# A change to a kernel

A Trainium2 kernel in raw Bass. Each change is traced through the code before it is run; then its result is given, and at the end why.

## The inputs

From the reference program:

~~~python
D_MODEL = 1024
BATCH = 1
SEQ = 512
DEPTH = 2
N_A = DEPTH // 2
N_B = DEPTH - N_A
POOL_WINDOWS = (2, 4, 8, 16)
N_GROUPS = len(POOL_WINDOWS)
GROUP_DIM = D_MODEL // N_GROUPS
N_HEADS = 8
HEAD_DIM = D_MODEL // (2 * N_HEADS)
V_DIM = 2 * HEAD_DIM
QK_WIDTH = N_HEADS * 2 * HEAD_DIM
V_WIDTH = N_HEADS * V_DIM
D_FF = 4 * D_MODEL
N_BUCKETS = 32
MAX_DISTANCE = 128
Q_BLOCK = 128
EPS = 1e-6
kernel_name = "yoco_pool_diffattn_hybrid"
_drawn_inputs = setup_inputs
def setup_inputs(seed: int = 0) -> dict:
    key = jax.random.key(seed)
    ks = jax.random.split(key, 24)
    f = jnp.float32
    nrm = lambda k, shape, sc: jax.random.normal(k, shape, f) * sc
    return {
        "x": nrm(ks[0], (BATCH, SEQ, D_MODEL), 1.0),
        "norm_mix": 1.0 + nrm(ks[1], (DEPTH, D_MODEL), 0.05),
        "norm_mlp": 1.0 + nrm(ks[2], (DEPTH, D_MODEL), 0.05),
        "pool_w": nrm(ks[3], (N_A, N_GROUPS, GROUP_DIM, GROUP_DIM), GROUP_DIM ** -0.5),
        "pool_scale": 1.0 + nrm(ks[4], (N_A, D_MODEL), 0.05),
        "kv_norm": 1.0 + nrm(ks[5], (D_MODEL,), 0.05),
        "w_kv": nrm(ks[6], (D_MODEL, QK_WIDTH + V_WIDTH), D_MODEL ** -0.5),
        "k_norm": 1.0 + nrm(ks[7], (HEAD_DIM,), 0.05),
        "rel_bias": nrm(ks[8], (N_BUCKETS, N_HEADS), 0.5),
        "w_q": nrm(ks[9], (N_B, D_MODEL, QK_WIDTH), D_MODEL ** -0.5),
        "q_norm": 1.0 + nrm(ks[10], (N_B, HEAD_DIM), 0.05),
        "lam_q1": nrm(ks[11], (N_B, HEAD_DIM), 0.1),
        "lam_k1": nrm(ks[12], (N_B, HEAD_DIM), 0.1),
        "lam_q2": nrm(ks[13], (N_B, HEAD_DIM), 0.1),
        "lam_k2": nrm(ks[14], (N_B, HEAD_DIM), 0.1),
        "subln": 1.0 + nrm(ks[15], (N_B, V_DIM), 0.05),
        "w_o": nrm(ks[16], (N_B, V_WIDTH, D_MODEL), V_WIDTH ** -0.5),
        "w_mlp_in": nrm(ks[17], (DEPTH, D_MODEL, D_FF), D_MODEL ** -0.5),
        "w_mlp_out": nrm(ks[18], (DEPTH, D_FF, D_MODEL), D_FF ** -0.5),
    }
def setup_inputs(seed=0):
    import zlib
    import numpy as np
    out = dict(_drawn_inputs(seed))
    spreads = {}
    factors = {'k_norm': 5.429,
     'q_norm': 5.02,
     'lam_k1': 3.189,
     'lam_q2': 3.628,
     'lam_k2': 5.322,
     'subln': 3.271}
    for name, (base, spread) in spreads.items():
        noise = np.random.default_rng([zlib.crc32(name.encode()), seed]).standard_normal(out[name].shape)
        drawn = base * np.exp(spread * noise) if base else spread * noise
        out[name] = __import__('jax').numpy.asarray(drawn.astype(out[name].dtype))
    for name, factor in factors.items():
        out[name] = (out[name] * factor).astype(out[name].dtype)
    return out
~~~

## The kernel

This version passes the check below. Parts that the changes do not touch are left out, as marked.

~~~python
import math
import numpy as np
import concourse.bass as bass
from concourse import mybir
from contextlib import ExitStack
D = 1024
S = 512
P = 128
KC = D // P
TT = S // P
WINDOWS = (2, 4, 8, 16)
G = len(WINDOWS)
GD = D // G
H = 8
HD = D // (2 * H)
FF = 4 * D
NB = 32
MAXD = 128
EPS = 1e-6
LAMBDA_INIT = 0.8 - 0.6 * math.exp(-0.3)
MASKED = -3.0e38
REL = 640
BAND = P + max(WINDOWS) - 1
UNIT = 2048
U_POOL = 0
U_MLP = (1, 53)
U_HEAD = 33
U_WO = 49
UNITS = 85
NF = 2
HALF_CHUNKS = FF // P // 2
C_MIX, C_MLP, C_PSCALE, C_KV, C_QN, C_KN, C_SUB = 0, 16, 32, 40, 48, 49, 50
N_PARAM = 51
def distance_buckets():
    rel = np.arange(S - 1, -1, -1)
    exact = NB // 2
    nf = np.maximum(rel, 1).astype(np.float32)
    large = exact + (np.log(nf / np.float32(exact)) / np.float32(math.log(MAXD / exact)) * np.float32(NB - exact)).astype(np.int32)
    bucket = np.where(rel < exact, rel, np.minimum(large, NB - 1))
    return (np.arange(NB)[:, None] == bucket[None, :]).astype(np.float32)
def pooling_bands():
    bands = np.zeros((P, 2, G, BAND), np.float32)
    for g, w in enumerate(WINDOWS):
        for p in range(P):
            for n in range(p, min(p + w, BAND)):
                bands[p, 0, g, n] = np.float32(1) / np.float32(min(w, n + 1))
                bands[p, 1, g, n] = np.float32(1) / np.float32(w)
            bands[p, :, g, p] -= np.float32(1)
    return bands
def build_program(nc, x, norm_mix, norm_mlp, pool_w, pool_scale, kv_norm, w_kv, k_norm, rel_bias,
# ... lines 51 to 53 left out
    ALU, ACT = mybir.AluOpType, mybir.ActivationFunctionType
    ctx = ExitStack()
    with ctx:
        def sb(name, shape, dt=F32):
            return ctx.enter_context(nc.sbuf_tensor(name, shape, dt))
        def sem(name):
            return ctx.enter_context(nc.semaphore(name))
# ... lines 61 to 66 left out
        a_high_buf = sb("a_high_buf", [P, HALF_CHUNKS, S], F32R)
        a_low_buf = sb("a_low_buf", [P, HALF_CHUNKS, S], F32R)
# ... lines 69 to 80 left out
        tok_rstd = sb("tok_rstd", [P, TT])
# ... lines 82 to 98 left out
        def region(at, n):
            return work[:, at:at + n]
# ... lines 101 to 114 left out
        x_tok = region(0, TT * D).rearrange("p (i d) -> p i d", i=TT)
        h_tok = region(4096, TT * D).rearrange("p (i d) -> p i d", i=TT)
# ... lines 117 to 123 left out
        def p1(i):
            return p1_all[:, P1_AT[i]:P1_AT[i] + P * (i + 1)]
        m_high_buf, m_low_buf = a_high_buf[:, KC:2 * KC, :], a_low_buf[:, KC:2 * KC, :]
        ACT_CHUNKS, DVE_CHUNKS = (4, 5, 6, 7, 0), (1, 2, 3)
        k_hi, k_lo = a_high_buf[:, 8, :], a_low_buf[:, 8, :]
        q_hi, q_lo = [a_high_buf[:, 9 + c, :] for c in range(2)], [a_low_buf[:, 9 + c, :] for c in range(2)]
        v_hi, v_lo = a_high_buf[:, 11, :], a_low_buf[:, 11, :]
        w_o_high, w_o_low = a_high_buf[:, 0:KC, :], a_low_buf[:, 0:KC, :]
        AT_PLACE = [(0, 0), (1, 0), (2, 0), (1, 384)]
        AT_COLS = [512, 512, 256]
        bank = [ctx.enter_context(nc.psum_tensor(f"bank{i}", [P, S], F32)) for i in range(8)]
        O, I = bank[0:4], bank[4:8]
        scratch = nc.dram_tensor("bias_by_distance", (H, P, REL), F32, kind="Internal").ap()
        x_landed = [sem(f"x_landed{i}") for i in range(TT)]
        bands_landed = sem("bands_landed")
        params_landed = sem("params_landed")
        lam_landed = sem("lam_landed")
        bias_in_landed = sem("bias_in_landed")
        w_landed = [sem(f"w_landed{i}") for i in range(2)]
        bias_stored = sem("bias_stored")
        t_landed = sem("t_landed")
        out_stored = sem("out_stored")
        w_high = sem("w_high")
        w_low = sem("w_low")
        pool_low = sem("pool_low")
        w_used = sem("w_used")
        consts_ready = sem("consts_ready")
        const_steps = sem("const_steps")
        params_turned = sem("params_turned")
        params_ready = sem("params_ready")
        bias_done = sem("bias_done")
        bias_rows_ready = sem("bias_rows_ready")
        tok_sq = sem("tok_sq")
        tok_rooted = sem("tok_rooted")
        tok_inverse = sem("tok_inverse")
        h_tok_ready = sem("h_tok_ready")
        xt_done = sem("xt_done")
        xt_copied = sem("xt_copied")
        mix_done = sem("mix_done")
        pool_done = sem("pool_done")
        lam_dot = sem("lam_dot")
        lam_exp = sem("lam_exp")
        lam_ready = sem("lam_ready")
        x_ready = sem("x_ready")
        h_high = sem("h_high")
        h_low = sem("h_low")
        norm_sq = sem("norm_sq")
        norm_sum = sem("norm_sum")
        norm_stat = sem("norm_stat")
        norm_rooted = sem("norm_rooted")
        norm_inverse = sem("norm_inverse")
        norm_spread = sem("norm_spread")
# ... lines 176 to 210 left out
        at_done = sem("at_done")
        at_high = sem("at_high")
        at_low = sem("at_low")
        pv_done = sem("pv_done")
        o_copied = sem("o_copied")
        o_stat = sem("o_stat")
        o_stat_kept = sem("o_stat_kept")
        o_rooted = sem("o_rooted")
        o_inverse = sem("o_inverse")
        o_spread = sem("o_spread")
        o_turned = sem("o_turned")
        o_ready = sem("o_ready")
        y_turned = sem("y_turned")
        y_copied = [sem(f"y_copied{i}") for i in range(2)]
        y_added = sem("y_added")
        CONST_STEPS = 8
        X_POOL = len(DVE_CHUNKS)
        X_MLP, X_WO = (X_POOL + 8, X_POOL + 32), X_POOL + 24
        H_POOL, H_MLP, H_K, H_Q, H_O = 0, (8, 40), 16, 24, 32
        OUT_MLP, OUT_WO = (0, 18), 12
        NORM_MLP, NORM_KV = (0, 2), 1
        POOL_UNITS = [1] + [U_HEAD + 2 + 2 * h for h in range(H)] + [U_WO + 1]
        def landed(u0, i=0):
            count = 16 * (u0 // 2 + 1)
            if u0 % 2 and u0 >= U_WO:
                count += 16 * H + 16
            return count + 16 * i
        def head_landed(n):
            return 16 * (U_HEAD // 2) + 32 * (n + 1)
        pool_v = pool_w[0].rearrange("g (k p) n -> p g k n", p=P)
        wk_v = w_kv.rearrange("(k p) n -> p k n", p=P)
        wq_v = w_q[0].rearrange("(k p) n -> p k n", p=P)
        wo_v = w_o[0].rearrange("(k p) n -> p k n", p=P)
        win_v = [w_mlp_in[l].rearrange("(k p) n -> p k n", p=P) for l in range(2)]
        wout_v = [w_mlp_out[l].rearrange("(k p) n -> p k n", p=P) for l in range(2)]
        def tile3(t, k):
            return t[:, :].rearrange("p (k n) -> p k n", k=k)
        block = ctx.enter_context(nc.Block())
        @block.sync
        def _(sp):
            for i in range(TT):
                sp.dma_start(x_tok[:, i, :], x[0, i * P:(i + 1) * P, :]).then_inc(x_landed[i], 16)
            sp.dma_start(band_sb, bands).then_inc(bands_landed, 16)
            sp.dma_start(param_rows[0:16, :], norm_mix.rearrange("l (k p) -> (l k) p", p=P)).then_inc(params_landed, 16)
# ... lines 255 to 268 left out
            def slot_free(u):
                sp.wait_ge(w_low, u - 1)
            def load_in(l, u, s, column):
                slot_free(u)
                sp.dma_start(tile3(raw[s], KC), win_v[l][:, :, bass.ds(column, 2 * P)]).then_inc(w_landed[s], 16)
# ... lines 274 to 299 left out
            for f in range(NF):
                for q in range(2):
                    u = U_WO + 2 * f + q
                    slot_free(u)
                    if u == U_WO:
                        for b in range(2):
                            sp.dma_start(tile3(raw[1][:, b * 1024:(b + 1) * 1024], 2),
                                         wo_v[:, 2 * b:2 * b + 2, 0:S]).then_inc(w_landed[1], 16)
                    else:
                        sp.dma_start(tile3(raw[u % 2], 4), wo_v[:, 4 * q:4 * q + 4, f * S:(f + 1) * S])\
                          .then_inc(w_landed[u % 2], 16)
            load_mlp(1)
            for f in range(NF):
                for i in range(TT):
                    sp.wait_ge(y_added, 4 * f + i + 1)
                    sp.dma_start(out[0, i * P:(i + 1) * P, f * S:(f + 1) * S], out_sb[:, i, f * S:(f + 1) * S])\
                      .then_inc(out_stored, 16)
            sp.wait_ge(out_stored, 16 * NF * TT)
        @block.gpsimd
        def _(pool):
            steps = [0]
            def done(instruction):
                steps[0] += 1
                instruction.then_inc(const_steps, 1)
                pool.wait_ge(const_steps, steps[0])
            done(pool.memset(ident[:, :], 0.0))
            done(pool.affine_select(out=ident[:, :], in_=ident[:, :], compare_op=ALU.not_equal, fill=1.0, base=0,
                                    pattern=[[-1, P]], channel_multiplier=1))
            done(pool.memset(all_ones[:, :], 1.0))
            done(pool.memset(a_high_buf[:, 0, :].bitcast(F32), 0.0))
            done(pool.memset(all_halves[:, :], 0.5))
            done(pool.memset(group_ones[:, :], 0.0))
            done(pool.memset(group_ones[0:HD, 0:1], 1.0))
            done(pool.memset(group_ones[HD:P, 1:2], 1.0))
            pool.memset(eps[:, :], EPS).then_inc(consts_ready, 1)
            def split_low(u):
                pool.wait_ge(w_high, u + 1)
                pool.tensor_tensor(w_low_buf[u % 2][:, :], raw[u % 2][:, :], w_high_buf[u % 2][:, :].bitcast(F32), ALU.subtract)\
                    .then_inc(pool_low, 1)
            split_low(POOL_UNITS[0])
            pool.wait_ge(bias_rows_ready, 2)
            pool.dma_start(scratch, bias_rows[0:H, :].unsqueeze(1).to_broadcast([H, P, REL])).then_inc(bias_stored, 16)
            pool.wait_ge(bias_stored, 16)
            pool.wait_ge(w_used, U_HEAD)
            for q in (q_hi, q_lo):
                done(pool.memset(q[0][HD:P, :].bitcast(F32), 0.0))
                done(pool.memset(q[1][0:HD, :].bitcast(F32), 0.0))
            for h in range(H):
                if h:
                    pool.wait_ge(s_taken, 8 * h)
                pool.dma_start(bias_tile, bass.AP(tensor=scratch.tensor, offset=h * P * REL + P - 1, ap=[[REL - 1, P], [1, S]]))\
                    .then_inc(t_landed, 16)
                split_low(POOL_UNITS[1 + h])
            split_low(POOL_UNITS[1 + H])
        @block.scalar
        def _(act):
            def split_high(u, s, landed_count, cols=UNIT):
                act.wait_ge(w_landed[s], landed_count)
                if not isinstance(u, int) or u >= 2:
                    act.wait_ge(w_used, u - 1)
                act.activation(w_high_buf[s][:, 0:cols], raw[s][:, 0:cols], ACT.Copy).then_inc(w_high, 1)
            def input_high(dst, src, gain):
                act.activation(dst, src, ACT.Copy, scale=gain).then_inc(h_high, 1)
            def norm_squares(n, chunks=range(KC)):
                for c in chunks:
                    if c >= 3:
                        act.wait_ge(norm_sum, 7 * n + c - 2)
                    act.activation(ssum if c == 0 else ring[(c - 1) % 2], xT[:, c, :], ACT.Square).then_inc(norm_sq, 1)
            def norm_root_step(n):
                act.wait_ge(norm_stat, n + 1)
                act.activation(norm_root[:, :], O[3][:, 0:2 * TT], ACT.Sqrt, scale=1.0 / D, bias=eps[:, 0:1])\
                   .then_inc(norm_rooted, 1)
            def prep_x(h_base, x_base, dst, gain, chunks=range(KC)):
                for c in chunks:
                    act.wait_ge(x_ready, x_base + c + 1)
                    input_high(dst[:, c, :], xT[:, c, :], params[:, gain + c:gain + c + 1])
            def hidden(c, k):
                for j in range(2):
                    cc, kk = c + j, k + j
                    s = j
                    act.wait_ge(z_taken, cc + 1)
                    if not isinstance(cc, int) or cc >= 2:
                        act.wait_ge(a_low, cc - 1)
                    act.activation(sq_buf[s], relu_buf[s], ACT.Square).then_inc(z_squared, 1)
                    act.wait_ge(z_squared, cc + 1)
                    act.activation(a_high_buf[:, bass.ds(kk, 1), :] if not isinstance(kk, int) else a_high_buf[:, kk, :],
                                   sq_buf[s], ACT.Copy).then_inc(a_high, 1)
            def mlp(l):
                for half in range(2):
# ... lines 389 to 402 left out
                    for f in range(NF):
# ... lines 404 to 409 left out
                        elif half == 1 and f == 1:
                            for q in range(3):
                                split_high(u + q, (u + q) % 2, landed(u + q))
                                if l == 0 and q == 0:
                                    prep_x(H_K, X_MLP[0] + 8, h_high_buf, C_KV, range(4))
                                    norm_squares(NORM_KV, range(4))
                            if l == 0:
                                split_high(U_HEAD, 1, head_landed(0))
                        else:
                            with act.Fori(0, 2) as r:
                                for j in range(2):
                                    split_high(u + j + 2 * r, (u + j) % 2, landed(u + j, r))
            act.wait_ge(consts_ready, 1)
            act.activation(tok_root[:, 0:1], eps[:, :], ACT.Sqrt).then_inc(tok_sq, 1)
            for i in range(TT):
                act.wait_ge(x_landed[i], 16)
                act.activation(h_tok[:, i, :], x_tok[:, i, :], ACT.Square, accum_out=tok_ss[:, i:i + 1]).then_inc(tok_sq, 1)
            act.wait_ge(tok_sq, TT + 1)
            act.activation(tok_root[:, :], tok_ss[:, :], ACT.Sqrt, scale=1.0 / D, bias=eps[:, 0:1]).then_inc(tok_rooted, 1)
            act.wait_ge(xt_done, TT)
            for n, c in enumerate(ACT_CHUNKS):
                if n == TT:
                    act.wait_ge(params_turned, 1)
                    act.activation(params[:, :], I[0][:, 0:N_PARAM], ACT.Copy).then_inc(params_ready, 1)
                act.activation(xT[:, c, :], bank[c][:, :], ACT.Copy).then_inc(xt_copied, 1)
            split_high(0, 0, 16)
            act.wait_ge(params_ready, 1)
            for c in range(KC):
                act.wait_ge(mix_done, c + 1)
                input_high(m_high_buf[:, c, :], I[c % 4][:, :], params[:, C_MIX + c:C_MIX + c + 1])
                if c == 4:
                    split_high(1, 1, 16)
                if c == 6:
                    act.wait_ge(bias_done, 1)
                    act.activation(bias_rows[0:H, 0:S], O[0][0:H, :], ACT.Copy).then_inc(bias_rows_ready, 1)
            act.wait_ge(lam_dot, 2)
            act.activation(lam_exps[:, :], lam_dots[:, :], ACT.Exp).then_inc(lam_exp, 1)
            prep_x(H_MLP[0], X_POOL, h_high_buf, C_MLP)
            mlp(0)
            def project(n):
                act.wait_ge(kf_ready, n + 1)
                act.activation(ksq, kf, ACT.Square).then_inc(kq_sq, 1)
            def project_q(n):
                act.wait_ge(qf_ready, n + 1)
                act.activation(qsq, qf, ACT.Square).then_inc(kq_sq, 1)
            def kq_roots(n):
                act.wait_ge(kq_stat, n + 1)
                act.activation(kq_root_buf[:, :], I[3][:, 0:16], ACT.Sqrt, scale=1.0 / HD, bias=eps[:, 0:1]).then_inc(kq_rooted, 1)
            def kq_highs(n):
                act.wait_ge(kn_ready, n + 1)
                act.activation(k_hi, kf, ACT.Copy).then_inc(kq_high, 1)
                act.wait_ge(qn_ready, n + 1)
                for c in range(2):
                    r = slice(c * HD, (c + 1) * HD)
                    act.activation(q_hi[c][r, :], qf[r, :], ACT.Copy, scale=qk_gain[r, 0:1]).then_inc(kq_high, 1)
            def v_highs(n):
                act.wait_ge(v_turned, n + 1)
                act.activation(v_hi, I[2][:, :], ACT.Copy).then_inc(v_high, 1)
            def bring_table(f):
                act.activation(table_cell[:, :], eps[:, :], f).then_inc(table_in, 1)
            def exps(h, tiles=range(TT)):
                for i in tiles:
                    act.wait_ge(max_ready, 4 * h + i + 1)
                    for c in range(2):
                        t = p1(i) if c == 0 else p2_ring[i % 2][:, 0:P * (i + 1)]
                        act.activation(t, t, ACT.Exp, bias=neg_max[:, 2 * i + c:2 * i + c + 1],
                                       accum_out=row_sum[:, 2 * i + c:2 * i + c + 1]).then_inc(exp_done, 1)
            def at_highs(h):
                act.wait_ge(at_done, h + 1)
                for b in range(3):
                    act.activation(a_high_buf[:, 12 + b, 0:AT_COLS[b]], O[b][:, 0:AT_COLS[b]], ACT.Copy).then_inc(at_high, 1)
            def o_roots(m, src, kept=False):
                if kept:
                    act.wait_ge(o_stat_kept, 1)
                else:
                    act.wait_ge(o_stat, m + 1)
                act.activation(o_root_buf[:, :], src, ACT.Sqrt, scale=1.0 / HD, bias=eps[:, 0:1]).then_inc(o_rooted, 1)
            def o_copies(h):
                act.wait_ge(pv_done, h + 1)
                act.activation(of, O[3][:, :], ACT.Copy).then_inc(o_copied, 1)
                act.activation(osq, O[3][:, :], ACT.Square).then_inc(o_copied, 1)
            def o_high(k):
                act.wait_ge(o_ready, k + 1)
                input_high(w_o_high[:, k, :], o_all[:, k, :], sub_gain[:, 0:1])
            prep_x(H_K, X_MLP[0] + 8, h_high_buf, C_KV, range(4, KC))
            norm_squares(NORM_KV, range(4, KC))
            prep_x(H_Q, X_MLP[0] + 8, a_high_buf, C_MIX + KC, range(4))
            norm_root_step(NORM_KV)
            prep_x(H_Q, X_MLP[0] + 8, a_high_buf, C_MIX + KC, range(4, KC))
            split_high(U_HEAD + 1, 0, landed(U_HEAD + 1), 1024)
            project(0)
            project_q(0)
            split_high(U_HEAD + 2, 1, head_landed(1))
            kq_roots(0)
            bring_table(ACT.Exp)
            kq_highs(0)
            v_highs(0)
            def head(h, first):
                exps(h)
                bring_table(ACT.Sqrt)
                split_high(U_HEAD + 3 + 2 * h, 0, landed(U_HEAD + 3, h), 1024)
                project(h + 1)
                project_q(h + 1)
                at_highs(h)
                split_high(U_HEAD + 4 + 2 * h, 1, head_landed(h + 2))
                kq_roots(h + 1)
                if not first:
# ... lines 517 to 520 left out
                v_highs(h + 1)
            head(0, True)
            with act.Fori(1, H - 1) as h:
                head(h, False)
# ... lines 525 to 546 left out
            def copy_residual(f):
                for i in (0, 2):
                    act.wait_ge(y_turned, 4 * f + i + 1)
                    act.activation(out_sb[:, i, f * S:(f + 1) * S], I[i][:, :], ACT.Copy).then_inc(y_copied[0], 1)
            mlp(1)
        @block.vector
        def _(dve):
            def f32(t):
                return t.bitcast(F32)
            def split_low(u, s, cols=UNIT):
                dve.wait_ge(w_high, u + 1)
                dve.tensor_tensor(w_low_buf[s][:, 0:cols], raw[s][:, 0:cols], f32(w_high_buf[s][:, 0:cols]), ALU.subtract)\
                   .then_inc(w_low, 1)
            def pass_low(n):
                dve.wait_ge(pool_low, n + 1)
                dve.memset(pass_cell[:, :], 0.0).then_inc(w_low, 1)
            def input_low(dst, src, gain, high):
                dve.scalar_tensor_tensor(dst, src, gain, f32(high), ALU.mult, ALU.subtract).then_inc(h_low, 1)
            def prep_x(h_base, hi, lo, gain, chunks=range(KC)):
                for c in chunks:
                    dve.wait_ge(h_high, h_base + c + 1)
                    input_low(lo[:, c, :], xT[:, c, :], params[:, gain + c:gain + c + 1], hi[:, c, :])
            def norm_sums(n, chunks=range(1, KC)):
                for c in chunks:
                    dve.wait_ge(norm_sq, 8 * n + c + 1)
                    if c > 1:
                        dve.wait_ge(norm_sum, 7 * n + c - 1)
                    dve.tensor_tensor(ssum, ssum, ring[(c - 1) % 2], ALU.add).then_inc(norm_sum, 1)
            def norm_invert(n):
                dve.wait_ge(norm_rooted, n + 1)
                dve.reciprocal(norm_rstd[:, :], norm_root[:, :].rearrange("p (i b) -> p i b", b=2)[:, :, 0]).then_inc(norm_inverse, 1)
                dve.wait_ge(norm_inverse, n + 1)
                dve.tensor_copy(rexp.rearrange("p (i n) -> p i n", i=TT), norm_rstd[:, :].unsqueeze(2).to_broadcast([P, TT, P]))\
                   .then_inc(norm_spread, 1)
            def norm_keep(n):
                dve.wait_ge(norm_turned, n + 1)
                dve.tensor_copy(rstd_bc, O[2][:, :]).then_inc(rstd_ready, 1)
                dve.wait_ge(rstd_ready, n + 1)
# ... lines 585 to 599 left out
            def mlp(l):
                for half in range(2):
# ... lines 602 to 617 left out
                    for f in range(NF):
# ... lines 619 to 627 left out
                        elif half == 1 and f == 1:
                            for q in range(4):
                                split_low(u0 + 13 + q, (u0 + 13 + q) % 2)
                                if q == 0:
                                    dve.wait_ge(x_ready, X_MLP[0] + 12)
                                    prep_x(H_K, h_high_buf, h_low_buf, C_KV, range(4))
                                    norm_sums(NORM_KV, range(1, 4))
                        else:
                            with dve.Fori(0, 2) as r:
                                for j in range(2):
                                    u = u0 + 8 + 4 * f + 1 + j
                                    split_low(u + 2 * r, u % 2)
                        for m in range(4):
                            if m < 3:
                                dve.wait_ge(out_done, OUT_MLP[l] + 6 * half + 3 * f + m + 1)
                            else:
                                dve.wait_ge(w_used, u0 + 8 + 4 * f + 4)
                            if l == 1 and half == 1:
                                if m % 2 == 0:
                                    dve.wait_ge(y_copied[0], 2 * f + m // 2 + 1)
                                y = out_sb[:, m, f * S:(f + 1) * S]
                                dve.tensor_tensor(y, y, O[m][:, :], ALU.add).then_inc(y_added, 1)
                            else:
                                dve.tensor_tensor(xT[:, 4 * f + m, :], xT[:, 4 * f + m, :], O[m][:, :], ALU.add).then_inc(x_ready, 1)
            def copy_residual(f):
                for i in (1, 3):
                    dve.wait_ge(y_turned, 4 * f + i + 1)
                    dve.tensor_copy(out_sb[:, i, f * S:(f + 1) * S], I[i][:, :]).then_inc(y_copied[1], 1)
            dve.memset(bias_rows[0:H, S:REL], MASKED).then_inc(bias_rows_ready, 1)
            dve.wait_ge(tok_rooted, 1)
            dve.reciprocal(tok_rstd[:, :], tok_root[:, :]).then_inc(tok_inverse, 1)
            dve.wait_ge(tok_inverse, 1)
            for i in range(TT):
                dve.tensor_scalar(h_tok[:, i, :], x_tok[:, i, :], tok_rstd[:, i:i + 1], None, ALU.mult).then_inc(h_tok_ready, 1)
            dve.wait_ge(xt_done, TT)
            for c in DVE_CHUNKS:
                dve.tensor_copy(xT[:, c, :], bank[c][:, :]).then_inc(x_ready, 1)
            split_low(0, 0)
            dve.wait_ge(params_ready, 1)
            for c in range(KC):
                dve.wait_ge(h_high, H_POOL + c + 1)
                input_low(m_low_buf[:, c, :], I[c % 4][:, :], params[:, C_MIX + c:C_MIX + c + 1], m_high_buf[:, c, :])
                if c == 4:
                    dve.wait_ge(lam_landed, 64)
                    for b in range(2):
                        dve.tensor_tensor_reduce(out=lam_junk, in0=lam_sb[:, 2 * b, :], in1=lam_sb[:, 2 * b + 1, :], scale=1.0,
                                                 scalar=0.0, op0=ALU.mult, op1=ALU.add, accum_out=lam_dots[:, b:b + 1]).then_inc(lam_dot, 1)
                        dve.wait_ge(lam_dot, b + 1)
            pass_low(0)
            dve.tensor_scalar(qk_gain[:, :], params[:, C_QN:C_QN + 1], params[:, C_KN:C_KN + 1], HD ** -0.5, ALU.mult, ALU.mult)
            dve.tensor_scalar(sub_gain[:, :], params[:, C_SUB:C_SUB + 1], 1.0 - LAMBDA_INIT, None, ALU.mult).then_inc(params_ready, 1)
            dve.wait_ge(xt_copied, len(ACT_CHUNKS))
            for c in range(KC + 1):
                if c < KC:
                    if c < KC - 1:
                        dve.wait_ge(pool_done, c + 1)
                    else:
                        dve.wait_ge(w_used, 1)
                    dve.scalar_tensor_tensor(xT[:, c, :], O[c % 4][:, :], params[:, C_PSCALE + c:C_PSCALE + c + 1], xT[:, c, :],
# ... lines 687 to 695 left out
            def take_k(n):
                dve.wait_ge(k_proj, n + 1)
                dve.tensor_tensor(kf, I[0][:, :], rstd_bc, ALU.mult).then_inc(kf_ready, 1)
            def take_q(n):
                dve.wait_ge(w_used, U_HEAD + 1 + 2 * n)
                dve.tensor_tensor(qf, I[1][:, :], rstd_bc, ALU.mult).then_inc(qf_ready, 1)
            def take_v(n):
                dve.wait_ge(w_used, U_HEAD + 2 + 2 * n)
                dve.tensor_tensor(vf, I[2][:, :], rstd_bc, ALU.mult).then_inc(vf_ready, 1)
            def kq_inverses(n):
                dve.wait_ge(kq_rooted, n + 1)
                dve.reciprocal(kq_rstd_buf[:, :], kq_root_buf[:, :]).then_inc(kq_inverse, 1)
                dve.wait_ge(kq_inverse, n + 1)
                for b, (dst, s) in enumerate(((ksq, k_spread), (qsq, q_spread))):
                    dve.tensor_copy(dst.rearrange("p (g d) -> p g d", d=HD),
                                    kq_rstd_buf[:, 8 * b:8 * b + 8].unsqueeze(2).to_broadcast([P, 8, HD])).then_inc(s, 1)
            def kq_norms(n):
                dve.wait_ge(k_turned, n + 1)
                dve.tensor_tensor(kf, kf, I[0][:, :], ALU.mult).then_inc(kn_ready, 1)
                dve.wait_ge(q_turned, n + 1)
                dve.tensor_tensor(qf, qf, I[1][:, :], ALU.mult).then_inc(qn_ready, 1)
            def kq_lows(n):
                dve.wait_ge(kq_high, 3 * n + 1)
                dve.tensor_tensor(k_lo, kf, f32(k_hi), ALU.subtract).then_inc(kq_low, 1)
                for c in range(2):
                    r = slice(c * HD, (c + 1) * HD)
                    dve.wait_ge(kq_high, 3 * n + 2 + c)
                    dve.scalar_tensor_tensor(q_lo[c][r, :], qf[r, :], qk_gain[r, 0:1], f32(q_hi[c][r, :]),
                                             ALU.mult, ALU.subtract).then_inc(kq_low, 1)
            def v_lows(n):
                dve.wait_ge(v_high, n + 1)
                dve.tensor_tensor(v_lo, I[2][:, :], f32(v_hi), ALU.subtract).then_inc(v_low, 1)
            def scores(h, i):
# ... lines 729 to 738 left out
                dve.wait_ge(s_taken, 8 * h + 2 * i + 2)
                dve.tensor_scalar(neg_max[:, 2 * i:2 * i + 2], row_max[:, 2 * i:2 * i + 2], -1.0, None, ALU.mult).then_inc(max_ready, 1)
            def combine(h, i):
                t2 = p2_ring[i % 2][:, 0:P * (i + 1)]
                dve.wait_ge(exp_done, 8 * h + 2 * i + 2)
                dve.reciprocal(row_inv[:, 2 * i:2 * i + 2], row_sum[:, 2 * i:2 * i + 2]).then_inc(inv_ready, 1)
                dve.wait_ge(inv_ready, 4 * h + i + 1)
                dve.tensor_scalar(t2, t2, row_inv[:, 2 * i + 1:2 * i + 2], neg_lam[:, 0:1], ALU.mult, ALU.mult).then_inc(second_scaled, 1)
                dve.wait_ge(second_scaled, 4 * h + i + 1)
                dve.scalar_tensor_tensor(p1(i), p1(i), row_inv[:, 2 * i:2 * i + 1], t2, ALU.mult, ALU.add).then_inc(a_ready, 1)
            def at_lows(h):
                for b in range(3):
                    dve.wait_ge(at_high, 3 * h + b + 1)
                    dve.tensor_tensor(a_low_buf[:, 12 + b, 0:AT_COLS[b]], O[b][:, 0:AT_COLS[b]],
                                      f32(a_high_buf[:, 12 + b, 0:AT_COLS[b]]), ALU.subtract).then_inc(at_low, 1)
            def o_inverses(m):
                dve.wait_ge(o_rooted, m + 1)
                dve.reciprocal(o_rstd_buf[:, :], o_root_buf[:, :].rearrange("p (i b) -> p i b", b=2)[:, :, 0]).then_inc(o_inverse, 1)
                dve.wait_ge(o_inverse, m + 1)
                dve.tensor_copy(osq.rearrange("p (i n) -> p i n", i=TT), o_rstd_buf[:, :].unsqueeze(2).to_broadcast([P, TT, P]))\
                   .then_inc(o_spread, 1)
            def o_norm(m, b):
                dve.wait_ge(o_turned, m + 1)
                dst = o_all[:, m, :] if isinstance(m, int) else o_all[:, bass.ds(m, 1), :]
                dve.tensor_tensor(dst, of, b[:, :], ALU.mult).then_inc(o_ready, 1)
            def o_low(k):
                dve.wait_ge(h_high, H_O + k + 1)
                input_low(w_o_low[:, k, :], o_all[:, k, :], sub_gain[:, 0:1], w_o_high[:, k, :])
            dve.wait_ge(x_ready, X_MLP[0] + 16)
            prep_x(H_K, h_high_buf, h_low_buf, C_KV, range(4, KC))
            norm_sums(NORM_KV, range(4, KC))
            prep_x(H_Q, a_high_buf, a_low_buf, C_MIX + KC, range(4))
            norm_invert(NORM_KV)
            prep_x(H_Q, a_high_buf, a_low_buf, C_MIX + KC, range(4, KC))
            split_low(U_HEAD + 1, 0, 1024)
            norm_keep(NORM_KV)
            take_k(0)
            take_q(0)
            kq_inverses(0)
            kq_norms(0)
            kq_lows(0)
            take_v(0)
            pass_low(1)
            dve.wait_ge(lam_ready, 1)
            def head(h, first):
                dve.wait_ge(t_landed, 16 * h + 16)
                scores(h, 0)
# ... lines 786 to 793 left out
                take_k(h + 1)
                split_low(U_HEAD + 3 + 2 * h, 0, 1024)
                take_q(h + 1)
                at_lows(h)
# ... lines 798 to 837 left out
            for f in range(NF):
# ... lines 839 to 845 left out
                if f == 0:
# ... lines 847 to 850 left out
                    split_low(U_WO + 4, 1)
            dve.wait_ge(x_ready, X_MLP[1])
            prep_x(H_MLP[1], h_high_buf, h_low_buf, C_MLP + KC, range(4, KC))
            mlp(1)
        @block.tensor
        def _(pe):
            def product(acc, w_hi, w_lo, m_hi, m_lo, start, stop):
                pe.matmul(acc, w_hi, m_hi, start=start, stop=False)
                pe.matmul(acc, w_hi, m_lo, start=False, stop=False)
                return pe.matmul(acc, w_lo, m_hi, start=False, stop=stop)
            def column(s, at):
                return w_high_buf[s][:, at:at + P], w_low_buf[s][:, at:at + P]
            def norm_stats(n):
                pe.wait_ge(norm_sum, 7 * (n + 1))
                for i in range(TT):
                    last = pe.matmul(O[3][:, 2 * i:2 * i + 2], ssum[:, i * P:(i + 1) * P], all_ones[:, :], start=True, stop=True)
                last.then_inc(norm_stat, 1)
            def norm_turn(n):
                pe.wait_ge(norm_spread, n + 1)
                for i in range(TT):
                    last = pe.transpose(O[2][:, i * P:(i + 1) * P], rexp[:, i * P:(i + 1) * P], ident[:, :])
                last.then_inc(norm_turned, 1)
            def in_unit(u, s, c, odd, h_base=None, hooks={}):
                pe.wait_ge(w_low, u + 1)
                for j in range(2):
# ... lines 876 to 879 left out
                    for kc in range(KC):
# ... lines 881 to 885 left out
                        last = product(acc[:, :], w_hi, w_lo, h_high_buf[:, kc, :], h_low_buf[:, kc, :], kc == 0, kc == KC - 1)
                    last.then_inc(in_first if j == 0 else w_used, 1)
            def out_unit(u, s, q, n_units, acc, inputs, ready, x_wait, by_token):
                pe.wait_ge(w_low, u + 1)
                for kk in range(4):
# ... lines 891 to 905 left out
            def mlp(l):
                for half in range(2):
# ... lines 908 to 914 left out
                    with pe.Fori(first, 4) as i:
                        for j in range(2):
                            in_unit(u0 + j + 2 * i, (u0 + j) % 2, c0 + 2 * j + 4 * i, j)
                    def ready(k):
                        pe.wait_ge(a_low, c0 + k + 1)
                    def inputs(k):
                        return a_high_buf[:, k, :], a_low_buf[:, k, :]
                    for f in range(NF):
                        def x_wait(m):
                            if l == 1 and half == 1 and f == 1:
                                pe.wait_ge(y_added, m + 1)
                            else:
                                pe.wait_ge(x_ready, X_MLP[l] + 8 * half + 4 * f + m + 1 - 4)
                        for q in range(4):
                            u = u0 + 8 + 4 * f + q
                            out_unit(u, u % 2, q, 4, O, inputs, ready, x_wait, l == 1 and half == 1)
                            if l == 1 and half == 1 and f == 0 and q < 2:
                                turn_stream(q)
            def turn_stream(f):
                pe.wait_ge(x_ready, X_MLP[1] + 8)
                pe.wait_ge(z_taken, 4 * HALF_CHUNKS)
                for i in range(TT):
                    if f:
                        pe.wait_ge(y_copied[i % 2], i // 2 + 1)
                    for m in range(4):
                        last = pe.transpose(I[i][:, m * P:(m + 1) * P], xT[:, 4 * f + m, i * P:(i + 1) * P], ident[:, :])
                    last.then_inc(y_turned, 1)
            pe.wait_ge(consts_ready, 1)
            for i in range(TT):
                pe.wait_ge(x_landed[i], 16)
                for c in range(KC):
                    last = pe.transpose(bank[c][:, i * P:(i + 1) * P], x_tok[:, i, c * P:(c + 1) * P], ident[:, :])
                last.then_inc(xt_done, 1)
            pe.wait_ge(params_landed, 16 * 7)
            pe.wait_ge(xt_copied, 1)
            pe.transpose(I[0][:, 0:N_PARAM], param_rows[0:N_PARAM, :], ident[0:N_PARAM, 0:N_PARAM]).then_inc(params_turned, 1)
            pe.wait_ge(bands_landed, 16)
            pe.wait_ge(params_ready, 1)
            pe.wait_ge(h_tok_ready, TT)
            for c in range(KC):
                if c >= 4:
                    pe.wait_ge(h_low, c - 3)
                pe.matmul(I[c % 4][:, :], a_high_buf[:, 0, 0:P], a_high_buf[:, 0, :], start=True, stop=False)
                for i in range(TT):
                    n = min(BAND, S - i * P)
                    last = pe.matmul(I[c % 4][:, i * P:i * P + n], h_tok[:, i, c * P:(c + 1) * P],
                                     band_sb[:, min(i, 1), c // (KC // G), 0:n], start=False, stop=i == TT - 1)
                last.then_inc(mix_done, 1)
                if c == 5:
                    pe.wait_ge(bias_in_landed, 32)
                    pe.wait_ge(xt_copied, len(ACT_CHUNKS))
                    pe.matmul(O[0][0:H, :], rel_sb[:, :], bucket_sb[0:NB, :], start=True, stop=True).then_inc(bias_done, 1)
            pe.wait_ge(w_low, 1)
            pe.wait_ge(bias_rows_ready, 2)
            for c in range(KC):
                g, d = c // (KC // G), c % (KC // G)
                if c < 4:
                    pe.wait_ge(x_ready, max(c, 1))
                else:
                    pe.wait_ge(x_ready, X_POOL + c - 3)
                pe.wait_ge(h_low, H_POOL + 2 * g + 2)
                for kc in range(GD // P):
                    w_hi, w_lo = column(0, (2 * g + kc) * GD + d * P)
                    last = product(O[c % 4][:, :], w_hi, w_lo, m_high_buf[:, 2 * g + kc, :], m_low_buf[:, 2 * g + kc, :],
                                   kc == 0, kc == GD // P - 1)
                last.then_inc(pool_done if c < KC - 1 else w_used, 1)
            mlp(0)
            def project(u, s, at, acc, hi, lo, done, chunks=range(KC), ready=None):
                for kc in chunks:
                    if ready is not None:
                        pe.wait_ge(h_low, ready + kc + 1)
                    w_hi, w_lo = column(s, at + kc * P)
                    last = product(acc[:, :], w_hi, w_lo, hi[:, kc, :], lo[:, kc, :], kc == 0, kc == KC - 1)
                if done is not None:
                    last.then_inc(done, 1)
            def kq_stats(n):
                pe.wait_ge(kq_sq, 2 * n + 2)
                for b, t in enumerate((ksq, qsq)):
                    for i in range(TT):
                        last = pe.matmul(I[3][:, 8 * b + 2 * i:8 * b + 2 * i + 2], t[:, i * P:(i + 1) * P], group_ones[:, :],
                                         start=True, stop=True)
                last.then_inc(kq_stat, 1)
            def o_stats(m, b):
                pe.wait_ge(o_copied, 2 * m + 2)
                for i in range(TT):
                    last = pe.matmul(b[:, 16 + 2 * i:18 + 2 * i], osq[:, i * P:(i + 1) * P], all_halves[:, :], start=True, stop=True)
                last.then_inc(o_stat, 1)
            def turn(src, b, ready, n, done):
                pe.wait_ge(ready, n + 1)
                for i in range(TT):
                    last = pe.transpose(b[:, i * P:(i + 1) * P], src[:, i * P:(i + 1) * P], ident[:, :])
                last.then_inc(done, 1)
            def scores(h, first):
                pe.wait_ge(kq_low, 3 * h + 3)
                if not first:
                    pe.wait_ge(at_low, 3 * h)
                for j in range(2 * TT):
                    i, c = j // 2, j % 2
                    if j == 3 and not first:
                        pe.wait_ge(o_copied, 2 * h)
                    if j >= 4:
                        pe.wait_ge(s_taken, 8 * h + j - 3)
                    n, q = P * (i + 1), slice(i * P, (i + 1) * P)
                    product(O[j % 4][:, 0:n], q_hi[c][:, q], q_lo[c][:, q], k_hi[:, 0:n], k_lo[:, 0:n], True, True).then_inc(s_done, 1)
            def turn_probs(h):
                pe.wait_ge(s_taken, 8 * h + 8)
                for i in range(TT):
                    pe.wait_ge(a_ready, 4 * h + i + 1)
                    for j in range(i + 1):
                        b, at = AT_PLACE[j]
                        at += (i - j) * P
                        last = pe.transpose(O[b][:, at:at + P], p1(i)[:, j * P:(j + 1) * P], ident[:, :])
                last.then_inc(at_done, 1)
            def values(h):
                pe.wait_ge(at_low, 3 * h + 3)
                for j in range(TT):
                    b, at = AT_PLACE[j]
                    n = S - j * P
                    last = product(O[3][:, j * P:S], v_hi[:, j * P:(j + 1) * P], v_lo[:, j * P:(j + 1) * P],
                                   a_high_buf[:, 12 + b, at:at + n], a_low_buf[:, 12 + b, at:at + n], j == 0, j == TT - 1)
                last.then_inc(pv_done, 1)
            pe.wait_ge(w_low, U_HEAD + 1)
            project(U_HEAD, 1, 0, I[0], h_high_buf, h_low_buf, k_proj, ready=H_K)
            norm_stats(NORM_KV)
            project(U_HEAD, 1, 1024, I[1], a_high_buf, a_low_buf, None, range(0, 6), ready=H_Q)
            norm_turn(NORM_KV)
            project(U_HEAD, 1, 1024, I[1], a_high_buf, a_low_buf, w_used, range(6, KC), ready=H_Q)
            pe.wait_ge(w_low, U_HEAD + 2)
            project(U_HEAD + 1, 0, 0, I[2], h_high_buf, h_low_buf, None, range(0, 4))
            kq_stats(0)
            project(U_HEAD + 1, 0, 0, I[2], h_high_buf, h_low_buf, None, range(4, 6))
            turn(ksq, I[0], k_spread, 0, k_turned)
            turn(qsq, I[1], q_spread, 0, q_turned)
            project(U_HEAD + 1, 0, 0, I[2], h_high_buf, h_low_buf, w_used, range(6, KC))
            pe.wait_ge(const_steps, CONST_STEPS + 4)
            def head(h, first):
                n = h + 1
                scores(h, first)
                if first:
                    turn(vf, I[2], vf_ready, 0, v_turned)
                pe.wait_ge(w_low, U_HEAD + 1 + 2 * n)
                project(None, 1, 0, I[0], h_high_buf, h_low_buf, k_proj)
                project(None, 1, 1024, I[1], a_high_buf, a_low_buf, w_used)
                turn_probs(h)
                pe.wait_ge(w_low, U_HEAD + 2 + 2 * n)
                pe.wait_ge(v_low, n)
                project(None, 0, 0, I[2], h_high_buf, h_low_buf, None, range(0, 1))
                if not first:
                    o_stats(h - 1, I[3])
                kq_stats(n)
                project(None, 0, 0, I[2], h_high_buf, h_low_buf, None, range(1, 4))
                turn(ksq, I[0], k_spread, n, k_turned)
                turn(qsq, I[1], q_spread, n, q_turned)
# ... lines 1068 to 1114 left out
_INS = ["x", "norm_mix", "norm_mlp", "pool_w", "pool_scale", "kv_norm", "w_kv", "k_norm", "rel_bias", "w_q", "q_norm",
        "lam_q1", "lam_k1", "lam_q2", "lam_k2", "subln", "w_o", "w_mlp_in", "w_mlp_out"]
def kernel(**inputs):
    import concourse.bacc as bacc
    from concourse.bass_utils import run_bass_kernel_spmd
    nc = bacc.Bacc("TRN2", target_bir_lowering=False, num_devices=1)
    arrays = {name: np.ascontiguousarray(inputs[name]) for name in _INS}
    arrays["bucket_rows"] = distance_buckets()
    arrays["bands"] = pooling_bands()
    args = [nc.dram_tensor(f"in_{n}_dram", a.shape, mybir.dt.from_np(a.dtype), kind="ExternalInput").ap() for n, a in arrays.items()]
    out = nc.dram_tensor("out_0_dram", (1, S, D), mybir.dt.float32, kind="ExternalOutput").ap()
    build_program(nc, *args, out)
    r = run_bass_kernel_spmd(nc, [{f"in_{n}_dram": a for n, a in arrays.items()}], core_ids=[0])
    return r.results[0]["out_0_dram"]
~~~

## The check

Each version is built for the chip and then run in the instruction-level simulator with its race detector on. The run must end, and the outputs must be finite and agree with the reference within bounds. A version can fail by a data race, a semaphore race, a deadlock, NaN or inf, wrong values, a read of memory that it has not written, or a refusal by the build. The simulator fills memory that was never written with NaN and refuses most reads of bytes that still belong to an earlier tile.

## Change 1, to the kernel above

~~~diff
--- before.py
+++ after.py
@@ -148,6 +148,7 @@
         pool_low = sem("pool_low")
         w_used = sem("w_used")
         consts_ready = sem("consts_ready")
+        zeros_ready = sem("zeros_ready")
         const_steps = sem("const_steps")
         params_turned = sem("params_turned")
         params_ready = sem("params_ready")
@@ -157,6 +158,7 @@
         tok_rooted = sem("tok_rooted")
         tok_inverse = sem("tok_inverse")
         h_tok_ready = sem("h_tok_ready")
+        h_tok_last = sem("h_tok_last")
         xt_done = sem("xt_done")
         xt_copied = sem("xt_copied")
         mix_done = sem("mix_done")
@@ -223,12 +225,13 @@
         y_turned = sem("y_turned")
         y_copied = [sem(f"y_copied{i}") for i in range(2)]
         y_added = sem("y_added")
-        CONST_STEPS = 8
+        CONST_STEPS = 7
         X_POOL = len(DVE_CHUNKS)
         X_MLP, X_WO = (X_POOL + 8, X_POOL + 32), X_POOL + 24
         H_POOL, H_MLP, H_K, H_Q, H_O = 0, (8, 40), 16, 24, 32
         OUT_MLP, OUT_WO = (0, 18), 12
         NORM_MLP, NORM_KV = (0, 2), 1
+        WARM_UP = 8
         POOL_UNITS = [1] + [U_HEAD + 2 + 2 * h for h in range(H)] + [U_WO + 1]
         def landed(u0, i=0):
             count = 16 * (u0 // 2 + 1)
@@ -322,11 +325,11 @@
                 steps[0] += 1
                 instruction.then_inc(const_steps, 1)
                 pool.wait_ge(const_steps, steps[0])
+            pool.memset(a_high_buf[:, 0, :].bitcast(F32), 0.0).then_inc(zeros_ready, 1)
             done(pool.memset(ident[:, :], 0.0))
             done(pool.affine_select(out=ident[:, :], in_=ident[:, :], compare_op=ALU.not_equal, fill=1.0, base=0,
                                     pattern=[[-1, P]], channel_multiplier=1))
             done(pool.memset(all_ones[:, :], 1.0))
-            done(pool.memset(a_high_buf[:, 0, :].bitcast(F32), 0.0))
             done(pool.memset(all_halves[:, :], 0.5))
             done(pool.memset(group_ones[:, :], 0.0))
             done(pool.memset(group_ones[0:HD, 0:1], 1.0))
@@ -428,7 +431,10 @@
             act.activation(tok_root[:, :], tok_ss[:, :], ACT.Sqrt, scale=1.0 / D, bias=eps[:, 0:1]).then_inc(tok_rooted, 1)
             act.wait_ge(xt_done, TT)
             for n, c in enumerate(ACT_CHUNKS):
-                if n == TT:
+                if n == 1:
+                    act.wait_ge(tok_inverse, 1)
+                    act.activation(h_tok[:, TT - 1, :], x_tok[:, TT - 1, :], ACT.Copy, scale=tok_rstd[:, TT - 1:TT]).then_inc(h_tok_last, 1)
+                if n == 3:
                     act.wait_ge(params_turned, 1)
                     act.activation(params[:, :], I[0][:, 0:N_PARAM], ACT.Copy).then_inc(params_ready, 1)
                 act.activation(xT[:, c, :], bank[c][:, :], ACT.Copy).then_inc(xt_copied, 1)
@@ -492,8 +498,9 @@
                 act.wait_ge(o_ready, k + 1)
                 input_high(w_o_high[:, k, :], o_all[:, k, :], sub_gain[:, 0:1])
             prep_x(H_K, X_MLP[0] + 8, h_high_buf, C_KV, range(4, KC))
+            prep_x(H_Q, X_MLP[0] + 8, a_high_buf, C_MIX + KC, range(1))
             norm_squares(NORM_KV, range(4, KC))
-            prep_x(H_Q, X_MLP[0] + 8, a_high_buf, C_MIX + KC, range(4))
+            prep_x(H_Q, X_MLP[0] + 8, a_high_buf, C_MIX + KC, range(1, 4))
             norm_root_step(NORM_KV)
             prep_x(H_Q, X_MLP[0] + 8, a_high_buf, C_MIX + KC, range(4, KC))
             split_high(U_HEAD + 1, 0, landed(U_HEAD + 1), 1024)
@@ -657,7 +664,7 @@
             dve.wait_ge(tok_rooted, 1)
             dve.reciprocal(tok_rstd[:, :], tok_root[:, :]).then_inc(tok_inverse, 1)
             dve.wait_ge(tok_inverse, 1)
-            for i in range(TT):
+            for i in range(TT - 1):
                 dve.tensor_scalar(h_tok[:, i, :], x_tok[:, i, :], tok_rstd[:, i:i + 1], None, ALU.mult).then_inc(h_tok_ready, 1)
             dve.wait_ge(xt_done, TT)
             for c in DVE_CHUNKS:
@@ -766,8 +773,9 @@
                 input_low(w_o_low[:, k, :], o_all[:, k, :], sub_gain[:, 0:1], w_o_high[:, k, :])
             dve.wait_ge(x_ready, X_MLP[0] + 16)
             prep_x(H_K, h_high_buf, h_low_buf, C_KV, range(4, KC))
+            prep_x(H_Q, a_high_buf, a_low_buf, C_MIX + KC, range(1))
             norm_sums(NORM_KV, range(4, KC))
-            prep_x(H_Q, a_high_buf, a_low_buf, C_MIX + KC, range(4))
+            prep_x(H_Q, a_high_buf, a_low_buf, C_MIX + KC, range(1, 4))
             norm_invert(NORM_KV)
             prep_x(H_Q, a_high_buf, a_low_buf, C_MIX + KC, range(4, KC))
             split_low(U_HEAD + 1, 0, 1024)
@@ -939,6 +947,9 @@
                     for m in range(4):
                         last = pe.transpose(I[i][:, m * P:(m + 1) * P], xT[:, 4 * f + m, i * P:(i + 1) * P], ident[:, :])
                     last.then_inc(y_turned, 1)
+            pe.wait_ge(zeros_ready, 1)
+            for _ in range(WARM_UP):
+                pe.matmul(I[3][:, :], a_high_buf[:, 0, 0:P], a_high_buf[:, 0, :], start=True, stop=True)
             pe.wait_ge(consts_ready, 1)
             for i in range(TT):
                 pe.wait_ge(x_landed[i], 16)
@@ -950,10 +961,13 @@
             pe.transpose(I[0][:, 0:N_PARAM], param_rows[0:N_PARAM, :], ident[0:N_PARAM, 0:N_PARAM]).then_inc(params_turned, 1)
             pe.wait_ge(bands_landed, 16)
             pe.wait_ge(params_ready, 1)
-            pe.wait_ge(h_tok_ready, TT)
+            pe.wait_ge(h_tok_ready, TT - 1)
+            pe.wait_ge(h_tok_last, 1)
             for c in range(KC):
                 if c >= 4:
                     pe.wait_ge(h_low, c - 3)
+                else:
+                    pe.wait_ge(xt_copied, c + 1)
                 pe.matmul(I[c % 4][:, :], a_high_buf[:, 0, 0:P], a_high_buf[:, 0, :], start=True, stop=False)
                 for i in range(TT):
                     n = min(BAND, S - i * P)
@@ -1035,8 +1049,9 @@
                 last.then_inc(pv_done, 1)
             pe.wait_ge(w_low, U_HEAD + 1)
             project(U_HEAD, 1, 0, I[0], h_high_buf, h_low_buf, k_proj, ready=H_K)
+            project(U_HEAD, 1, 1024, I[1], a_high_buf, a_low_buf, None, range(0, 1), ready=H_Q)
             norm_stats(NORM_KV)
-            project(U_HEAD, 1, 1024, I[1], a_high_buf, a_low_buf, None, range(0, 6), ready=H_Q)
+            project(U_HEAD, 1, 1024, I[1], a_high_buf, a_low_buf, None, range(1, 6), ready=H_Q)
             norm_turn(NORM_KV)
             project(U_HEAD, 1, 1024, I[1], a_high_buf, a_low_buf, w_used, range(6, KC), ready=H_Q)
             pe.wait_ge(w_low, U_HEAD + 2)
~~~

### Trace

1. The hunks, in order.
 - New semaphores `zeros_ready` and `h_tok_last`.
 - `CONST_STEPS` goes from 8 to 7; `WARM_UP = 8`.
 - Pool: the zero memset of `a_high_buf[:, 0, :]` moves to the front and increments `zeros_ready` instead of passing through `done`.
 - ScalarE: at `n == 1` it writes `h_tok[:, 3, :]`; the copy of `params` from `I[0]` moves from `n == 4` to `n == 3`.
 - ScalarE tail: chunk 0 of the H_Q prep moves before `norm_squares(NORM_KV, range(4, KC))`.
 - VectorE: three `h_tok` slices instead of four; H_Q chunk 0 moves before `norm_sums`.
 - TensorE: 8 warm-up matmuls into `I[3]` (bank 7); waits `h_tok_ready` 3, `h_tok_last` 1, and `xt_copied` c+1 for c below 4; Q chunk 0 projected into `I[1]` before `norm_stats`.

2. Constant steps. The remaining `done(...)` calls are ident memset, affine_select, `all_ones`, `all_halves`, and three on `group_ones`: 7. The four q memsets bring `const_steps` to 11, and TensorE waits for `CONST_STEPS + 4` = 11. Each `pool.wait_ge(const_steps, steps[0])` uses the running count, so the removal shifts nothing else. The number agrees.

3. Are the zeros in place before their first read? `pe.wait_ge(zeros_ready, 1)` precedes the warm-up, and the increment sits on the memset itself, so it fires on completion. The later zero matmuls of the mix come after that same wait in TensorE's program. The next Pool instruction writes `ident`, a different buffer, so the missing Pool wait after the memset exposes nothing. Pool's later memsets in `a_high_buf` and `a_low_buf` hit chunks 9 and 10. The next writers of chunk 0 follow TensorE's work through the `mix_done`, `h_high` chain. Closed.

4. Warm-up matmuls. Operands `a_high_buf[:, 0, 0:P]` and `a_high_buf[:, 0, :]` are those of the existing mix matmul; output is 512 fp32, one bank. No other engine touches bank 7 before `xt_done`. The transposes into `bank[7]` follow on TensorE, and the Trainium skill's TensorE page states that MATMULs start and complete in program order, so the last transpose lands after the zeros. Could the set written-bits spoil a transpose? Even an addition would be onto 0. All columns of bank 7 are then covered by i = 0..3 times 128. Finite and harmless.

5. ScalarE's new write of `h_tok[:, 3, :]`. The earlier writer is ScalarE's own Square; `act.wait_ge(tok_sq, TT + 1)` requires the dummy's 1 plus 4 squares = 5, so that write has completed. `tok_rstd` comes from VectorE, and `act.wait_ge(tok_inverse, 1)` sits on its reciprocal. `x_tok[:, 3, :]` was waited for with `x_landed[3]`. Copy with a `[P, 1]` scale is the form that `input_high` uses. The product is x times rstd, the value VectorE formed before. VectorE's loop now covers 0, 1, 2, giving `h_tok_ready` = 3; TensorE waits 3 and `h_tok_last` 1, so every slice has a writer and a wait.

6. Does the later read of `x_tok` meet an overwriter? The copies into `xT` begin at `n == 0`, with no wait for VectorE's `x_tok` reads even before the change. The `xT` declaration is left out; the chunk copies are unchanged. VectorE's copies of chunks 1 to 3 can run beside the new read, so an overlay of `xT` on `x_tok[:, 3]` would matter. In the old order ScalarE could already write `xT` chunk 4 while VectorE read `x_tok`, and VectorE's copies could run beside TensorE-independent work only after all its own reads. The printed lines give no overlay, and TensorE reads `xT` and the streams as separate live data; nothing printed supports a clash. `lam_junk` is written after `h_high` 5, which ScalarE raises after the new instruction. The remaining scratch uses come after `mix_done`.

7. The moved `params` copy and the mix banks. ScalarE's order is bank 4, `h_tok` slice, bank 5, bank 6, params, bank 7, bank 0; `xt_copied` is 1, 2, 3, 4, 5 after banks 4, 5, 6, 7, 0. Formerly `params_ready` 1 implied that banks 4 to 7 were all copied; now it implies only 4 to 6. Can the mix overwrite bank 7 too early? For c = 0, 1, 2, 3 the bank is `I[c]` = 4, 5, 6, 7 and the wait is 1, 2, 3, 4, matching each copy exactly. For bank 4, `params_ready` also covers the read of the turned parameters. c = 4 waits `h_low` 1, as before; c = 5 waits `xt_copied` 5 before writing `O[0]`. The suspected race is closed by the new `else` branch.

8. Cycles at the start. ScalarE at `n == 1` needs `tok_inverse`, which needs `tok_rooted`, issued earlier on ScalarE. At `n == 3` it needs `params_turned`; TensorE gives that after `xt_copied` 1 and the parameter DMAs. TensorE waits for `h_tok_last` only after issuing the parameter transpose. No circle forms.

9. H_Q chunk 0, ScalarE and VectorE. `h_high` counts: H_K ends at 24, H_Q chunk 0 is 25. VectorE waits `H_Q + 0 + 1` = 25 in the same order on its side, so both counters keep their meaning. Is `a_high_buf[:, 0, :]` still being read by mlp(0)? ScalarE first passes H_K chunk 7, whose wait is `x_ready` 11 + 8 + 8 = 27. VectorE's 27th increment (m = 3, last f) follows `w_used` at `u0 + 8 + 4 * f + 4`, the end of the last out unit. VectorE itself waits `x_ready` 27 before writing `a_low_buf`. Safe.

10. Cycles there. ScalarE's squares c = 4, 5, 6, 7 wait `norm_sum` 9, 10, 11, 12. VectorE has already made 10 by chunks 1 to 3; the 11th comes from c = 4 after H_Q chunk 0's low, which needs only `h_high` 25, raised before the squares. It advances: c = 7 waits 12, the sum of c = 5.

11. TensorE's split projection. Ranges 0, 1 to 5, 6 to 7 cover eight chunks; `start` falls only at kc = 0 and `stop` at 7. The new first piece waits `h_low` 25, which VectorE reaches without `norm_stat`. `norm_stats` then writes `O[3]` and `norm_turn` `O[2]`, not bank 5, so the open group in `I[1]` keeps its bits. Was `I[1]` free? The z values of mlp(0) had been consumed before TensorE's own `a_low` waits for the out units. `w_used` is still raised once, at the end.

12. Forecast. The riskiest new access is the mix's write of bank 7 while ScalarE may still copy it; `pe.wait_ge(xt_copied, c + 1)` closes it. Counts, buffers and wait order all agree, leaving only the unprinted placement of `xT` as residue. The version should pass.

Verdict before the run: it passes the check (chance of passing: 92 in 100).

### Result

The version passed the check.

## Why change 1 passed

A near version failed with a data race:

~~~text
PsumBankConflict: PSUM bank conflict (core 0): PE WRITE(bank7) and the earlier Activation READ(bank7) both use PSUM bank 7, partitions 0-31, and nothing orders them: the earlier instruction is Activation instruction #12 and engine PE is only synchronized with Activation instructions through #11.
Prior Instruction I-583 : ACT Activation out=[dt.float32@xT_set+3584:[[4096, 128], [1, 512]]] in=[dt.float32@bank7_set:[[512, 128], [1, 512]], 0, 1, 0] func=ActivationFunctionType.Copy  update:S[xt_copied]++1
[cut]
~~~

From that version to this one:

~~~diff
--- before.py
+++ after.py
@@ -967,4 +967,6 @@
                 if c >= 4:
                     pe.wait_ge(h_low, c - 3)
+                else:
+                    pe.wait_ge(xt_copied, c + 1)
                 pe.matmul(I[c % 4][:, :], a_high_buf[:, 0, 0:P], a_high_buf[:, 0, :], start=True, stop=False)
                 for i in range(TT):
~~~

The rule comes from the Trainium skill's PSUM page: two engines must not touch one bank and quadrant at once, so the accesses need a semaphore between them. The message applies it to bank 7.

The kernel before the change copied `params` at `n == TT`, after the copies of banks 4, 5, 6 and 7. `pe.wait_ge(params_ready, 1)` therefore ordered all four copies before the mix.

With the copy at `n == 3`, ScalarE's order is the dummy Sqrt (1), four Squares (2 to 5), Sqrt (6), bank 4 (7), the `h_tok` slice (8), bank 5 (9), bank 6 (10), `params` (11), bank 7 (12). `params_ready` now reaches only #11. The near version's message says exactly this: "synchronized with Activation instructions through #11", the earlier read being #12, out at `xT_set+3584`, which is 7 × 512, chunk 7.

The cut message does not show the TensorE instruction; it is likely the zero matmul into `I[c % 4]` at c = 3.

In this version `pe.wait_ge(xt_copied, c + 1)` makes c = 3 wait for 4, and the fourth increment is the bank 7 copy. At c = 0, 1 and 2 the waits 1, 2 and 3 match banks 4, 5 and 6.

On a chip. No chip run of this version is shown, and a pass in the simulator leaves that open.

The trace in hindsight. Step 7 decided it: it saw that `params_ready` now covers banks 4 to 6 only, as the near version's message confirms, and paired waits 1 to 4 with the copies. Step 6 rested partly on left-out lines: "The remaining scratch uses come after `mix_done`" is a guess about buffers whose declarations are not printed. Its doubt about `xT` lying over `x_tok` is settled by the message, which names `xT_set` as a tensor of its own with rows of 4096 elements, while `x_tok` is a slice of `work`. Step 11's claim that `I[1]` was free leans on the left-out parts of `mlp` and `in_unit`; the race detector's pass settles it for the simulator.

To carry over. When an instruction that signals a semaphore is moved earlier on its engine, list the earlier instructions that its signal used to cover, and check that each PSUM bank read now falling after it is covered by another wait before another engine touches that bank and quadrant.
